# A change to a kernel

A Trainium2 kernel in Tile. Each change is traced through the code before it is run; then its result is given, and at the end why.

## The inputs

From the reference program:

~~~python
D_MODEL = 1024
BATCH = 1
SEQ = 256
DEPTH = 1
DEC_BATCH = 8
DEC_SEQ = 4
PAST_LEN = 2048
PAGE_SIZE = 128
D_CONV = D_MODEL // 2
CONV_WIDTH = 31
D_SSM = D_MODEL // 2
SSM_GROUP = 16
SSM_GROUPS = D_SSM // SSM_GROUP
SSM_STATE = 64
N_EXPERTS = 32
TOP_K = 4
D_FF = D_MODEL
SWIGLU_LIMIT = 7.0
SWIGLU_ALPHA = 1.702
DT_MIN = 1e-3
DT_MAX = 1e-1
LN_EPS = 1e-5
DN_ALPHA = (2 * DEPTH) ** 0.25
DN_BETA = (8 * DEPTH) ** -0.25
IN_COLS = 2 * D_CONV + D_SSM + 2 * D_MODEL
kernel_name = "gated_conv_s5_moe_decoder_step"
_first_inputs = setup_inputs
_narrow_inputs = setup_inputs
~~~

The reference program's inputs, by name, type and shape:

~~~text
x_prompt: float32 [1, 256, 1024]
x_sample: float32 [8, 4, 1024]
state_conv: float32 [1, 8, 30, 512]
state_ssm_re: float32 [1, 8, 32, 64]
state_ssm_im: float32 [1, 8, 32, 64]
c_prompt: float32 [1, 1024]
c_sample: float32 [8, 1024]
w_ada: float32 [1, 1024, 6144]
b_ada: float32 [1, 6144]
w_in: float32 [1, 1024, 3584]
b_in: float32 [1, 3584]
w_dw: float32 [1, 31, 512]
b_dw: float32 [1, 512]
conv_ln_g: float32 [1, 512]
conv_ln_b: float32 [1, 512]
w_pw: float32 [1, 512, 1024]
b_pw: float32 [1, 1024]
lam_re: float32 [1, 32, 64]
lam_im: float32 [1, 32, 64]
log_dt: float32 [1, 32]
b_re: float32 [1, 32, 64, 16]
b_im: float32 [1, 32, 64, 16]
c_re: float32 [1, 32, 16, 64]
c_im: float32 [1, 32, 16, 64]
d_skip: float32 [1, 32, 16]
w_sv: float32 [1, 512, 1024]
b_sv: float32 [1, 1024]
w_sg: float32 [1, 512, 1024]
b_sg: float32 [1, 1024]
w_out: float32 [1, 1024, 1024]
b_out: float32 [1, 1024]
ln1_g: float32 [1, 1024]
ln1_b: float32 [1, 1024]
w_router: float32 [1, 1024, 32]
b_router: float32 [1, 32]
w1: float32 [1, 32, 1024, 2048]
b1: float32 [1, 32, 2048]
w2: float32 [1, 32, 1024, 1024]
b2: float32 [1, 32, 1024]
ln2_g: float32 [1, 1024]
ln2_b: float32 [1, 1024]
~~~

## The kernel

This version passes the check below. Parts that the changes do not touch are left out, as marked.

~~~python
import concourse.bass as bass
from concourse import mybir
F32 = mybir.dt.float32
I32 = mybir.dt.int32
U32 = mybir.dt.uint32
BF16 = mybir.dt.bfloat16
F32R = mybir.dt.float32r
AF = mybir.ActivationFunctionType
ALU = mybir.AluOpType
PSUM = bass.MemoryType.PSUM
P = 128
LEAD, KEEP = 2, 4
ON = {"B00": "V", "B01": "V", "B20": "V", "B21": "V", "B31": "V", "C10": "V", "C11": "V", "C20": "V", "C21": "V", "C30":
      "V", "C31": "V", "C40": "V", "C41": "V", "H2": "G", "L11": "V", "M0": "G", "M1": "G", "M2": "G", "R00": "V", "R01": "G",
      "R11": "G", "R21": "G", "R31": "G", "T00": "V", "T01": "A", "T02": "V", "T03": "A", "T10": "V", "T11": "A", "T20": "V",
      "T21": "A", "T30": "V", "T32": "V", "U01": "A", "U02": "V", "U03": "V", "U11": "A", "U12": "V", "U22": "V", "U23": "V",
      "U30": "G", "U32": "V", "W0": "V", "W2": "V", "W4": "V", "a0": "G", "a2": "G", "b01": "V", "b02": "V", "b03": "V", "b11":
      "V", "b20": "V", "b21": "V", "b22": "V", "b23": "V", "b30": "G", "b32": "G", "b33": "V", "g2": "G", "l2": "G", "l5": "G",
      "l6": "G", "m5": "V", "m7": "V", "n31": "G", "n33": "G", "n51": "G", "o0": "V", "o2": "V", "o3": "V", "o6": "V", "o7": "V",
      "p2": "G", "p6": "G", "pw4": "V", "q10": "G", "q11": "G", "q12": "G", "q15": "G", "q2": "G", "q5": "G", "q9": "G", "s1":
      "G", "sg2": "G", "sv0": "G", "x0": "V", "x1": "V", "x2": "V", "x3": "V", "y00": "A", "y10": "A", "y12": "A", "y21": "V",
      "y22": "A", "y31": "V", "z0": "V", "z1": "V", "z2": "V", "z3": "V", "z4": "V", "z6": "V"}
ORDER = """C3 w0 C2 C0 W0 C1 s0 s1 w1 W1 s2 w2 W2 s3 U0 g0 U1 U3 U2 w3 m t C4 a0 D3 W3 S0 r m D1 S1 S2 L0 D1 R0 L1 R1 m m g1 R2 a1 T m
# ... lines 24 to 27 left out
MED = {"hh0": 0, "mg0": 0, "hh1": 1, "mg1": 1, "cb": 2, "mgh0": 2, "cs": 3, "mgh1": 3, "bb": 4, "H0": 4, "ge": 4, "sq": 4,
       "vh": 4, "xsq0": 4, "H1": 5, "yh": 5, "xa0": 5, "zs": 6, "rs": 6, "xa1": 6, "U": 7, "sv2": 7,
       "xsq1": 7, "b1m": 2, "v": 8, "hm0": 8, "scr": 7, "r4": 9, "yx": 9, "hm1": 9}
SBUF = 212 * 1024 - 4352
MAGIC = 12582912.0
TWO_PI = 6.283185
ALPHA = 2.0 ** 0.25
EPS = 1e-5
ENG = mybir.EngineType
NE = 32
NB = 9
TAIL = 0
NONE = 512
class Mem:
    def __init__(self, nc, size):
        nc.alloc_sbuf_tensor("sbuf", (P, size // 4), F32, side="right")
        self.nc, self.base, self.size, self.n = nc, nc.sbuf_top, size, 0
    def at(self, off, shape, dt, name):
        self.n += 1
        return self.nc.alloc_sbuf_tensor_at(f"{name}.{self.n}", list(shape), dt, offset=self.base + off)[:]
class Region:
    def __init__(self, mem, lo, hi):
        self.mem, self.lo, self.hi, self.tags = mem, lo, hi, {}
    def take(self, size):
        o = self.lo
        self.lo += -(-size // 32) * 32
        assert self.lo <= self.hi, (self.lo, self.hi)
        return o
    def reserve(self, tag, size, bufs=1):
        if tag not in self.tags:
            self.tags[tag] = [self.take(size) for _ in range(bufs)]
        return self.tags[tag]
    def tile(self, shape, dt, name, tag=None, bufs=1):
        size = 2 if dt == BF16 else 4
        for n in shape[1:]:
            size *= n
        o = self.reserve(tag or name, size, bufs)
        o.append(o.pop(0))
        return self.mem.at(o[-1], shape, dt, name)
class Slots:
    def __init__(self, mem, offs, words):
        self.mem, self.ready, self.words, self.held = mem, list(offs), words, {}
    def get(self, name, at=0):
        assert self.ready and name not in self.held, (name, list(self.held))
        self.held[name] = self.ready.pop(self.ready.index(at) if at else 0)
        return self.view(name, name)
    def view(self, name, new, lo=0, n=None):
        return self.mem.at(self.held[name] + 4 * lo, (P, n or self.words), F32, new)
    def free(self, *names):
        self.ready += [self.held.pop(n) for n in names]
def front(tc, A, O, cst, wr, mo, ms, fp, pm, hp, hl, h2, h2d, cm, posm, cnt, modd, rsc, b1h):
# ... lines 79 to 82 left out
    def psum(name, bufs=4, tag="mm"):
        return pm.tile([P, 512], F32, tag=tag, bufs=bufs, name=name)
    def tr(name):
        return psum(name, 3, "tr")
    def small(shape, name, dt=F32, r=fp):
        return r.tile(shape, dt, name)
    o = fp.take(2240)
    early, late = (Region(fp.mem, o, o + 2240) for _ in range(2))
    def med(name, shape=(4, 288), low=None):
        n = 1
        for d in shape:
            n *= d
        t = (ms.view(name, low) if low else ms.get(name, mo[MED[name]]))[:, 0:n]
        if len(shape) == 2:
            return t.rearrange("p (a b) -> p a b", a=shape[0])
        return t.rearrange("p (a b c) -> p a b c", a=shape[0], b=shape[1])
    def part(name, new, i, n):
        return ms.view(name, f"{new}{i}", 288 * n * i, 288 * n).rearrange("p (a b) -> p a b", a=n)
    def h512(name):
        return fp.tile([P, 512], F32, tag="sg", bufs=2, name=name)
    def split(x, hi, lo, e=nc.vector):
        nc.scalar.copy(hi.bitcast(F32R), x)
        e.tensor_tensor(lo.bitcast(F32R), x, hi, op=ALU.subtract)
    def on(key, least="V"):
        return {"V": V, "G": g, "A": nc.scalar}[ON.get(key, least)]
    def cp(key, out, in_, least="A"):
        e = on(key, least)
        (e.copy if e is nc.scalar else e.tensor_copy)(out, in_)
    def wsplit(name, x, half, k, e):
        hi = fp.tile([P, 1024], F32, tag="hi", bufs=3, name=f"{name}h{half}")
        lo = wr.view(name, f"{name}l{half}", 1024 * half, 1024)
        split(x[:, 1024 * half:1024 * half + 1024], hi, lo, e)
        return [y.rearrange("p (k n) -> p k n", k=k) for y in (hi, lo)]
    def mm3(out, w, x, ks=None, late=False):
        n = len(w)
        for k in ks or range(n):
            (wh, wl), (xh, xl) = ([a.bitcast(F32R) for a in p] for p in (w[k], x[k]))
            nc.tensor.matmul(out, wh, xh, start=k == 0, stop=False)
            nc.tensor.matmul(out, wh, xl, start=False, stop=False)
            if not late:
                nc.tensor.matmul(out, wl, xh, start=False, stop=k == n - 1)
        for k in range(n) if late else ():
            nc.tensor.matmul(out, w[k][1].bitcast(F32R), x[k][0].bitcast(F32R), start=False, stop=k == n - 1)
    def tp(out, in_):
        n = in_.shape[0]
        nc.tensor.transpose(out, in_, ident[0:n, 0:n])
    q = nc.scalar
    g = nc.gpsimd
    V = nc.vector
# ... lines 132 to 135 left out
    def load_ada0(k):
        wada.append(slot(f"wada0_{k}"))
        nc.sync.dma_start(wada[k], A["w_ada"][0, k * P:(k + 1) * P, 0:2048])
# ... lines 139 to 159 left out
    def vcol(n, j):
        return vt[:, off[n] + j:off[n] + j + 1]
    def vcols(n, k=8):
        return vt[:, off[n]:off[n] + k]
# ... lines 164 to 170 left out
    def mod_k(ps, k, w):
        for c in range(4):
            nc.tensor.matmul(ps[32 * c:32 * c + 32, :], cT[:, k, :], w[:, c * 512:c * 512 + 512],
                             start=k == 0, stop=k == 7, tile_position=(0, 32 * c))
    def mod_end(gi, m):
        pt = tr(f"tm{gi}")
        for i in range(4):
            tp(pt[:, i * P:i * P + P], m[:, i * P:i * P + P])
        o = small([P, 16, 9], f"md{gi}")
        tt(o.rearrange("p (c i) s -> p c i s", c=4), pt.rearrange("p (i c s) -> p c i s", i=4, c=4)[:, :, :, 0:9],
           vt[:, 16 * gi:16 * gi + 16].rearrange("p (c i) -> p c i", c=4).unsqueeze(3).to_broadcast([P, 4, 4, 9]), op=ALU.add)
        return o
# ... lines 183 to 199 left out
    def frac(x, tmp):
        V.tensor_scalar(tmp, x, MAGIC, None, op0=ALU.add)
        V.tensor_scalar(tmp, tmp, MAGIC, None, op0=ALU.subtract)
        tt(x, x, tmp, op=ALU.subtract)
# ... lines 204 to 237 left out
    def bc16(x):
        return x.unsqueeze(2).to_broadcast([P, 16, 16])
# ... lines 240 to 245 left out
    Q = [slot("Qre").rearrange("p (a s c) -> p a s c", a=16, s=4),
# ... lines 247 to 257 left out
    G = ((slice(0, 64), slice(0, 16)), (slice(64, 128), slice(16, 32)))
# ... lines 259 to 280 left out
    H = [med(f"H{i}", (16, 73)) for i in range(2)]
# ... lines 282 to 284 left out
    W = [slot(f"W{i}").rearrange("p (a q) -> p a q", a=16) for i in range(2)]
    def w_tr(n, ps):
        i, j = n // 4, n % 4
        for a in range(4):
            tp(ps[:, a * P:a * P + P], Q[i][:, 4 * j + a].rearrange("p s c -> p (s c)"))
        return n, ps
    def w_out(n, ps):
        i, j = n // 4, n % 4
        cp(f"W{n}", W[i][:, 4 * j:4 * j + 4], ps.rearrange("p (a q) -> p a q", a=4))
# ... lines 294 to 315 left out
    def weights():
        for nm in ORDER:
# ... lines 318 to 323 left out
            elif s == "q":
                yield nm, "w_in", 6 + j // 2, j % 2, 8
            elif s == "o" and j % 2 == 0:
                for n in ("sg", "sv"):
                    yield f"{n}{j}", f"w_{n}", j // 4, j // 2 % 2, 4
            elif s == "p" and j in (0, 2, 4, 6):
                yield f"pw{j}", "w_pw", j // 4, j // 2 % 2, 4
        for j in range(8):
            yield f"o{j}", "w_out", j // 2, j % 2, 8
    loads, nw, seen, md_n = [], 0, set(), 0
    for nm in ORDER:
        if nm == "m" and md_n % 9 < 8:
            loads.append((nw, 1, "w_ada", 8 + md_n // 9 * 8 + md_n % 9))
        md_n += nm == "m"
# ... lines 338 to 340 left out
    for i, (nm, n, b, *_) in enumerate(halves):
        if (n, b) not in seen:
            seen.add((n, b))
            loads.append((i - LEAD, 0, n, b))
# ... lines 345 to 347 left out
    def pump(n=None, b=None):
        while loads and (len(wr.ready) > KEEP or n and (n, b) not in loaded):
            m, i = loads.pop(0)
            t = loaded[m, i] = slot(f"{m}{i}")
            nc.sync.dma_start(t, A[m][i] if m != "w_ada" else A[m][0, i % 8 * P:(i % 8 + 1) * P, i // 8 * 2048:(i // 8 + 1) * 2048])
        return loaded.get((n, b))
    ws, todo, half = {}, iter(halves), {}
    def ahead(n=1):
        for _ in range(n):
            x = next(todo, None)
            if x:
                nm, n_, b, h, k = x
                ws[nm] = wsplit(f"{n_}{b}", pump(n_, b), h, k, on(nm, "G" if nm[0] in "po" else "V")) + [f"{n_}{b}"]
    def used(j):
        n = ws.pop(j)[2]
        half[n] = half.get(n, 0) + 1
        if half[n] == 2:
            wr.free(n)
# ... lines 366 to 369 left out
    for k in range(10):
        if k < 8:
# ... lines 372 to 375 left out
            else:
                e.tensor_scalar(x, x, md0[:, 8 + k, 0:1], md0[:, k, 0:1], op0=ALU.mult, op1=ALU.add)
        if k % 2 and k > 2:
            n = (k - 3) // 2
            split(hp[n], hh[n // 2][:, n % 2 * 2:n % 2 * 2 + 2], hl[n], on(f"M{n}"))
# ... lines 381 to 396 left out
    def proj(nm, x=hx, ps=None, ks=None):
        ps = ps or psum(f"z{nm}")
        h, l, _ = ws[nm]
        mm3(ps[:, 0:288], [(h[:, k], l[:, k]) for k in range(8)], x, ks, nm == "s0")
        if not ks or 7 in ks:
            used(nm)
        return ps[:, 0:288]
    ahead(3)
    cb = med("cb", (4, 286))
    cs = med("cs", (4, 8, 34))
# ... lines 407 to 412 left out
    U = med("U", (16, 72))
    X = {}
    def st_s(j):
        ps = proj(f"s{j}")
        nc.scalar.activation(zs[:, j], ps, AF.Identity, bias=vcol("b_in", 8 + j))
        ahead()
    def st_w(n):
        X[f"w{n}"] = [w_tr(i, tr(f"tW{i}")) for i in (2 * n, 2 * n + 1)]
    def st_W(n):
        for x in X[f"w{n}"]:
            w_out(*x)
        if n == 3:
            wr.free("Qre", "Qim")
    def st_C(k):
        make_cl(k)
        if k == 4:
            wr.free("pb")
            ms.free("s4a", "s4b")
    def st_U(r):
        for s in range(4):
            o = U.rearrange("p (j r) n -> p r j n", r=4)[32 * s:32 * s + 32, r]
            i_ = zs.rearrange("p j (n s) -> p s j n", s=4)[32 * r:32 * r + 32, s]
            cp(f"U{r}{s}", o, i_, "G" if s % 2 else "A")
    def st_g(j):
        pg = proj(f"g{j}")
        X["sg"] = h512(f"sgl{j}")[:, 0:288]
        nc.scalar.activation(X["sg"], pg, AF.Sigmoid, bias=vcol("b_in", 4 + j))
        ahead()
    def st_a(j):
        pa, sg = proj(f"a{j}"), X["sg"]
        V.scalar_tensor_tensor(cb[:, j, 30:286], pa[:, 0:256], vcol("b_in", j), sg[:, 0:256], op0=ALU.add, op1=ALU.mult)
        V.scalar_tensor_tensor(cs[:, j, :, 30:34], pa[:, 256:288].rearrange("p (s i) -> p s i", i=4), vcol("b_in", j),
                               sg[:, 256:288].rearrange("p (s i) -> p s i", i=4), op0=ALU.add, op1=ALU.mult)
        ahead()
    def st_e(_):
        g.dma_start(O["conv_s"], cs[:, :, :, 4:34])
        g.dma_start(O["conv_p"], cb[:, :, 256:286])
    v = []
    def vt_(j):
        if not v:
            v.append(med("v"))
        return v[0][:, j, 0:256] if isinstance(j, int) else v[0][:, j, 0:256]
    def conv2(j):
        V.tensor_scalar(vt_(j), cb[:, j, 0:256], wd[:, 0, j:j + 1], vcol("b_dw", j), op0=ALU.mult, op1=ALU.add)
        yield
        for k in range(1, 31):
            V.scalar_tensor_tensor(vt_(j), cb[:, j, k:k + 256], wd[:, k, j:j + 1], vt_(j), op0=ALU.mult, op1=ALU.add)
            yield
    def conv1(j, n):
        for k in range(31):
            t = fp.tile([P, n, 256], F32, tag="tap", bufs=2, name=f"tap{k}") if k else vt_(slice(j, j + n))
            for i in range(n):
                nc.scalar.activation(t[:, i], cb[:, j + i, k:k + 256], AF.Identity, scale=wd[:, k, j + i:j + i + 1],
                                     bias=0.0 if k else vcol("b_dw", j + i))
            if k:
                g.tensor_tensor(vt_(slice(j, j + n)), vt_(slice(j, j + n)), t, op=ALU.add)
            yield
    taps = {"D": (x for j in range(2) for x in conv2(j)), "A": conv1(2, 2)}
    def st_D(n):
        for _ in range(n):
            next(taps["D"], None)
    def st_A(n):
        for _ in range(n):
            next(taps["A"], None)
    vs = small([P, 4, 8, 4], "vs")
    def st_x(i):
        w = X[f"x{i}"] = slot(f"win{i}")
        t = w[:, 0:992].rearrange("p (s i k) -> p s i k", s=8, i=4)
        c = cs[:, i]
        c = bass.AP(tensor=c.tensor, offset=c.offset, ap=[c.ap[0], [34, 8], [1, 4], [1, 31]])
        w = wd[:, :, i].unsqueeze(1).unsqueeze(1).to_broadcast([P, 8, 4, 31])
        on(f"x{i}", "G").tensor_tensor(t, c, w, op=ALU.mult)
    def st_X(i):
        t = X[f"x{i}"][:, 0:992].rearrange("p (s i k) -> p s i k", s=8, i=4)
        V.tensor_reduce(vs[:, i], t, axis=mybir.AxisListType.X, op=ALU.add)
        wr.free(f"win{i}")
    gts = {}
    def gt(j):
        j = (j + 8) % 16
        if j // 6 not in gts:
            gts[j // 6] = slot(f"gt{j // 6}")
        return gts[j // 6][:, (j % 6) * 288:(j % 6) * 288 + 288]
    def st_q(j):
        ps = proj(f"q{j}")
        nc.scalar.activation(gt(j), ps, AF.Sigmoid, bias=vcol("b_in", 12 + j))
        ahead()
        X["gates"] = X.get("gates", 0) + 1
        if X["gates"] == 16:
            ms.free("hh0", "hh1")
    def st_m(_):
        next(steps)
    ssm = small([P, 2, 16, 8], "ssm")
    def st_S(n):
# ... lines 506 to 511 left out
        S = []
        for i in range(2):
            ps = psum(f"S{a0}_{i}")
            for a in range(na):
                nc.tensor.matmul(ps[:, a * 72:a * 72 + 72], W[i][:, a0 + a], U[:, a0 + a], start=True, stop=True)
            S.append(ps[:, 0:na * 72].rearrange("p (a n) -> p a n", a=na))
        sl = slice(a0, a0 + na)
# ... lines 519 to 526 left out
    def scan(i):
        wro = X["wro"]
        V.tensor_tensor_scan(wro[:, i * 1024:i * 1024 + 1024], X["r4"], wro[:, i * 1024:i * 1024 + 1024], 0.0, op0=ALU.mult, op1=ALU.add)
    after = (slice(1, 64), slice(0, 63)), (slice(72, 73), slice(63, 64))
    def st_r(_):
        X["r4"] = med("r4", (16, 64)).rearrange("p a n -> p (a n)")
        r4v = X["r4"].rearrange("p (a n) -> p a n", a=16)
        nc.scalar.copy(r4v, mag[:, 3].unsqueeze(2).to_broadcast([P, 16, 64]))
        g.memset(r4v[:, :, 0:1], 0.0)
# ... lines 536 to 572 left out
    def st_L(i):
        clt.append(slot(f"CL{i}").rearrange("p (a k c) -> p a k c", k=4, a=16))
        g.memset(clt[i], 0.0)
        for n, (rr, cc) in enumerate(G):
            cp(f"L{i}{n}", clt[i][rr, :, :, cc], cld[i][rr])
        if i:
            wr.free("CLd")
    def st_t(_):
        X["T"] = slot("T").rearrange("p (a q) -> p a q", a=16)
        g.memset(X["T"], 0.0)
        X["dg"] = h512("dg")[0:32].rearrange("p (a c) -> p a c", a=16)
        tt(X["dg"], ident[0:32, 0:32].unsqueeze(1).to_broadcast([32, 16, 32]), dsk.unsqueeze(2).to_broadcast([32, 16, 32]), op=ALU.mult)
    def st_T(_):
        ps, T, dg = psum("T"), X["T"], X["dg"]
        pv = ps.rearrange("p (j q) -> p j q", j=4)
        for j in range(4):
            for n in range(5):
                for r in range(4):
# ... lines 591 to 594 left out
                    elif n == 2:
                        nc.tensor.matmul(o[:, 0:32], ident[0:32, 0:32], dg[:, a], start=False, stop=True, **pos)
                    else:
                        nc.tensor.matmul(o[:, 32:P], bq[:, n - 3, a], clt[n - 3][:, a, 0:3].rearrange("p k c -> p (k c)"),
# ... lines 599 to 603 left out
    def st_y(r):
# ... lines 605 to 607 left out
        for j in range(4):
            a = 4 * j + r
            nc.tensor.matmul(ps[:, j], X["T"][:, a], U[:, a], start=True, stop=False)
            for i in range(2):
                nc.tensor.matmul(ps[:, j], clt[i][:, a].rearrange("p k c -> p (k c)"), H[i][:, a, 0:72], start=False, stop=i == 1)
# ... lines 613 to 637 left out
    def proj4(nm, j, x):
        h, l, _ = ws[f"{nm}{j - j % 2}"]
        c = slice(j % 2 * P, j % 2 * P + P)
        ps = psum(f"{nm}{j}")
        mm3(ps[:, 0:288], [(h[:, k, c], l[:, k, c]) for k in range(4)], x)
        if j % 2:
            used(f"{nm}{j - 1}")
            ahead()
        return ps[:, 0:288]
    def mg(j):
        return X["mg"][j][:, 0]
# ... lines 649 to 652 left out
    def st_M(_):
        g1c, a2, b2 = md[1][:, 0:8], md[2][:, 0:8], md[1][:, 8:16]
        X.update(g1c=g1c, a2=a2, b2=b2)
        g.tensor_tensor(gb, g1c, vcols("b_out").unsqueeze(2).to_broadcast(b9), op=ALU.mult)
        g.tensor_scalar(a2, a2, 1.0, None, op0=ALU.add)
        g.tensor_tensor(t9, a2, vcols("ln1_b").unsqueeze(2).to_broadcast(b9), op=ALU.mult)
        g.tensor_tensor(b2, b2, t9, op=ALU.add)
        g.tensor_tensor(a2, a2, vcols("ln1_g").unsqueeze(2).to_broadcast(b9), op=ALU.mult)
        g.tensor_scalar(lga[:, 0:8], vcols("ln1_g"), ALPHA, None, op0=ALU.mult)
        g.tensor_scalar(lga[:, 8:16], vcols("ln1_b"), ALPHA, None, op0=ALU.mult)
    def b84(x, h):
        return x[:, 4 * h:4 * h + 4, 1:9].unsqueeze(3).to_broadcast([P, 4, 8, 4])
    def smp(x):
        return x[:, :, 256:288].rearrange("p j (s i) -> p j s i", i=4)
# ... lines 667 to 681 left out
    def st_E(_):
        st_D(100)
        st_A(100)
        fp.tags["hi"].insert(0, min(fp.tags["tap"]))
        ms.free("cb", "cs")
        X["on512"] = small([P, P], "on512", r=late2)
        g.memset(X["on512"], 1.0 / 512.0)
        g.tensor_tensor(v[0][:, :, 256:288].rearrange("p j (s i) -> p j s i", i=4), vs,
                        vcols("b_dw", 4).unsqueeze(2).unsqueeze(3).to_broadcast([P, 4, 8, 4]), op=ALU.add)
# ... lines 691 to 704 left out
    M = (P, P, 32)
    lgt = small([P, 3, 32], "lgt", r=late)
    lgb = small([P, 3, 32], "lgb", r=late)
    def st_i(_):
        wrt = X["wrt"] = small([P, 8, 32], "wrt", r=late2)
        q.dma_start(wrt, A["w_router"][0].rearrange("(k p) e -> p k e", p=P))
        X["brt"] = small([P, 32], "brt", r=late)
        q.dma_start(X["brt"], A["b_router"].to_broadcast([P, 32]))
        X["tri"] = small([P, P], "tri", r=late2)
        q.dma_start(X["tri"], A["params"][:, 480:608])
    def st_I(_):
# ... lines 716 to 723 left out
        X["h2b"] = fp.tile([P, 2, 1024], F32, "h2b", "tab")
# ... lines 725 to 727 left out
    def st_h(i):
        m = M[i + 1]
        for h in range(2):
            ps = psum(f"h2b{i}_{h}")
            for k in range(4):
                nc.tensor.matmul(ps[0:m, k * P:k * P + P], X["bb"][i][:, 4 * h + k], ident, start=True, stop=True)
            nc.scalar.copy(X["h2b"][0:m, i, 512 * h:512 * h + 512], ps[0:m])
        ps = psum(f"lgb{i}")
        for k in range(8):
            nc.tensor.matmul(ps[0:m, 0:32], X["bb"][i][:, k], X["wrt"][:, k], start=k == 0, stop=k == 7)
        for t in (2,) if i else (0, 1):
            tt(lgb[0:m, t], ps[0:m, 0:32], X["brt"][0:m], op=ALU.add)
# ... lines 740 to 777 left out
    def st_k(_):
        ps = tr("g2")
        tp(ps[0:72, 0:P], md[2][:, 8:16].rearrange("p c s -> p (c s)"))
        g2 = h512("g2")[0:72, 0:P]
        nc.scalar.copy(g2, ps[0:72, 0:P])
        nc.sync.dma_start(modd.rearrange("s (c p) -> c s p", c=8), g2)
# ... lines 784 to 814 left out
    def mean_mm(j):
        nc.tensor.matmul(pmu[:, 0:288], on1k, xa[j // 4][:, j % 4], start=j == 0, stop=j == 7)
# ... lines 817 to 820 left out
    for j in range(8):
        ps = first[j][:, 0:288] if j < 3 else proj(f"o{j}", mp)
        ahead()
        xj = xa[j // 4][:, j % 4]
        V.scalar_tensor_tensor(xj[:, 0:256], ps[:, 0:256], g1c[:, j, 0:1], xj[:, 0:256], op0=ALU.mult, op1=ALU.add)
        ts = late.tile([P, 8, 4], F32, tag="ts", bufs=2, name=f"ts{j}")
# ... lines 827 to 839 left out
    def quads(ps, w, x, h, cols):
        for i in range(4):
            nc.tensor.matmul(ps[32 * i:32 * i + 32, cols], w[i], x[h][:, i, cols], start=h == 0, stop=h == 1, tile_position=(0, 32 * i))
# ... lines 843 to 858 left out
    for i, r in enumerate((cst["pm32"][:, 0:1], cst["pm32"])):
        for t in range(3):
            nc.tensor.matmul(ps[0:M[t], 96 + t:97 + t] if i == 0 else ps[0:M[t], 32 * t:32 * t + 32], ev[i][:, t * P:t * P + M[t]], r,
                             start=True, stop=True)
    nc.scalar.activation(rsc[:, 0:2], ps[:, 96:98], AF.Sqrt, bias=cst["eps"])
    nc.scalar.activation(rsc[0:32, 2:3], ps[0:32, 98:99], AF.Sqrt, bias=cst["eps"][0:32])
# ... lines 865 to 873 left out
    def to_rows(t, h):
        ps, m = psum(f"th{t}_{h}"), M[t]
        for i in range(4):
            tp(ps[0:m, i * P:i * P + P], hm[h][:, i, t * P:t * P + m])
        c = slice(512 * h, 512 * h + 512)
        V.scalar_tensor_tensor(h2[0:m, t, c], ps[0:m], rsc[0:m, t:t + 1], h2b[0:m, t // 2, c], op0=ALU.mult, op1=ALU.add)
# ... lines 880 to 896 left out
    to_rows(0, 1)
    nc.tensor.matmul(ps, tri, msk, start=True, stop=False)
    nc.tensor.matmul(ps[:, 1:3], ones[:, 0:1].to_broadcast([P, P]), msk[:, 0:1].to_broadcast([P, 2, 32]), start=False, stop=False)
    nc.tensor.matmul(ps[:, 2], ones[:, 0:1].to_broadcast([P, P]), msk[:, 1], start=False, stop=True)
    V.tensor_copy(cnt[32:33], ps[32:33, 2])
    V.scalar_tensor_tensor(posm, ps, 1.0, msk, op0=ALU.add, op1=ALU.mult)
# ... lines 903 to 920 left out
def moe(tc, sb, wring, pm, ident, iotaj, h2, h2d, h2off, cm, posm, cnt, b1s3, sel, place, acc, accs, w1, w2, tail, pre, ln_rows, first, final):
# ... lines 922 to 924 left out
    def at_(o, shape, name):
        return sb.mem.at(o, shape, F32, name)
    def bank(tag, name):
        return pm.tile([P, 512], F32, tag=tag, bufs=1, name=name)
    o_ac, o_g1, o_sg, o_ht, o_yp, o_y1, o_g, o_gst, o_ac2, o_atx, o_tab = (
        place[n] for n in ("acts", "g1", "sg", "ht", "ysp", "y1", "G", "gst", "acts2", "atx", "tab"))
    acts = [at_(o + 1024 * j, [P, 256], f"acts{2 * i + j}") for i, o in enumerate((o_ac, o_ac2, o_ac2 + 2048)) for j in range(2)]
    ats = [at_(o + 1024 * j, [P, 256], f"at{2 * i + j}") for i, o in enumerate((o_sg, o_atx)) for j in range(2)]
    gs, gsx = (at_(h2off + 4096 * i, [P, 1024], f"gs{i}") for i in range(2))
    ht, htx = at_(o_ht, [P, 8, P], "ht"), at_(h2off + 8192, [P, 8, P], "htx")
    tabs = [(t[:, 0:2], t[:, 2:3].bitcast(U32)) for t in (at_(o_tab + 32 * i, [P, 3], f"tab{i}") for i in range(5))]
    ysp = at_(o_yp, [P, 1024], "ysp")
    ysx = at_(o_y1, [P, 1024], "ysx")
    wt = {}
    b1v = b1s3.rearrange("p (u c n) -> p u c n", u=2, c=4)
    todo = [(e, i) for e in range(NE) for i in range(12)]
    at = (NE - 1) * 12 + TAIL
    todo[at:at] = [(NE, i) for i in range(len(tail))]
    def load(n):
        for e, i in todo[:n]:
            t = wring.get(f"w_{e}_{i}").rearrange("p (h d) -> p h d", h=2)
            if e == NE:
                tail[i](t)
            elif i < 8:
                nc.sync.dma_start(t.rearrange("p h d -> p (h d)"), w1[e, i * P:(i + 1) * P, :])
            else:
                nc.sync.dma_start(t, w2[e, (i - 8) * 2 * P:(i - 7) * 2 * P, :].rearrange("(h p) d -> p h d", p=P))
            wt.setdefault(e, []).append(t)
        del todo[:n]
    def done(e, ks):
        wring.free(*(f"w_{e}_{k}" for k in ks))
        load(len(ks))
    def onehot(e, lo=None, o=o_g):
        s = at_(o, [P, 3, P], f"S_{e}_{lo}")
        if lo is None:
            o, bc = s.rearrange("p t (n s) -> p t n s", n=2), [P, 3, 2, 64]
            i, x = iotaj[:, 0:64].unsqueeze(1).unsqueeze(2), posm[:, :, e:e + 2].unsqueeze(3)
        else:
            o, bc = s, [P, 3, P]
            i, x = iotaj[:, lo:lo + P].unsqueeze(1), posm[:, :, e:e + 1]
        nc.vector.tensor_tensor(o, i.to_broadcast(bc), x.to_broadcast(bc), op=ALU.is_equal)
        return s
    def lists(e, s, tab, pair):
        nm, n = f"_{e}_{pair}", 4 if pair else 2
        (tf, ti), ps = tab, pm.tile([P, 512], F32, tag="m", bufs=2, name=f"li_{e}_{pair}")
        for t in range(3):
            nc.tensor.matmul(ps[:, 0:n], s[:, t], cm[:, t].rearrange("p e c -> p (e c)")[:, 2 * e:2 * e + n], start=t == 0, stop=t == 2)
        nc.vector.tensor_scalar(tf[:, 0:1], ps[:, 1:2], float(NONE), None, op0=ALU.add)
        nc.vector.tensor_copy(ti, tf[:, 0:1])
        for i in range(2) if pair else ():
            nc.vector.tensor_copy(tf[64 * i:64 * i + 64, 1:2], ps[64 * i:64 * i + 64, 2 * i:2 * i + 1])
        if not pair:
            nc.vector.tensor_copy(tf[:, 1:2], ps[:, 0:1])
    def fetch(g, tab):
        nc.gpsimd.indirect_dma_start(out=g, out_offset=None, in_=h2d, in_offset=bass.IndirectOffsetOnAxis(ap=tab[1], axis=0),
                                     bounds_check=287, oob_is_err=False)
    def columns(nm, gs=gs):
        for h in range(2):
            tp = pm.tile([P, 4, P], F32, tag="m", bufs=2, name=f"gt{nm}_{h}")
            for i in range(4):
                nc.tensor.transpose(tp[:, i], gs[:, P * (4 * h + i):P * (4 * h + i) + P], ident)
            (nc.vector.tensor_copy if h else nc.scalar.copy)(ht[:, 4 * h:4 * h + 4], tp)
    def columns_x(nm, m):
        r = slice(64 * m, 64 * m + 64)
        tp = pm.tile([P, 8, 64], F32, tag="m", bufs=2, name=f"gt{nm}")
        for k in range(8):
            nc.tensor.transpose(tp[:, k], gsx[r, P * k:P * k + P], ident[r, r])
        nc.scalar.copy(htx[:, :, r], tp)
    def silu(nm, a, g, m=0):
        g1 = at_(o_g1 + 1024 * m, [P, 256], f"g1{nm}")
        nc.vector.tensor_scalar_min(g1, g[:, 0:256], 7.0)
        sg = at_(o_sg + 1024 * m, [P, 256], f"sg{nm}")
        nc.scalar.activation(sg, g1, AF.Sigmoid, scale=1.702)
        nc.vector.tensor_scalar(a, g[:, 256:512], -7.0, 7.0, op0=ALU.max, op1=ALU.min)
        nc.vector.scalar_tensor_tensor(a, a, 1.0, g1, op0=ALU.add, op1=ALU.mult)
        nc.vector.tensor_tensor(a, a, sg, op=ALU.mult)
    def ff1_mm(e, h, w, outs, fill={}):
        for c, (o, tp) in enumerate(outs):
            nc.tensor.matmul(o, sel[0:96, e:e + 1].to_broadcast([96, w]), b1v[0:96, :, c, :], start=True, stop=False, tile_position=tp)
        for k in range(8):
            if k in fill:
                fill[k]()
            wk = wt[e][k].rearrange("p u (c n) -> p c u n", c=4)
            for c, (o, tp) in enumerate(outs):
                nc.tensor.matmul(o, h[:, k], wk[:, c], start=False, stop=k == 7, tile_position=tp)
    def ff1(e, b, fill={}):
        gu = bank("ABC"[b and 1 + b % 2], f"gu_{e}_{b}")
        outs = [(gu[32 * c:32 * c + 32, :].rearrange("p (u n) -> p u n", u=2), (0, 32 * c)) for c in range(4)]
        h = htx[:, :, 32 * b - 64:32 * b - 32] if b > 1 else ht[:, :, 64 * (e % 2) + 32 * b:64 * (e % 2) + 32 * b + 32]
        ff1_mm(e, h, 32, outs, fill)
        silu(f"_{e}_{b}", acts[b], gu, b % 2)
    def act_tr(nm, bs, tag="D"):
        tp = bank(tag, f"at{nm}")
        for m, (a, t) in enumerate(bs):
            for h in range(2):
                o = 256 * m + 128 * h
                nc.tensor.transpose(tp[:, o:o + P], a[:, h * P:h * P + P], ident)
        for m, (a, t) in enumerate(bs):
            nc.scalar.copy(t, tp[:, 256 * m:256 * m + 256])
    def ff2(e, b, ys, r, fill={}):
        y = bank("CBA"[b and 1 + b % 2], f"y_{e}_{b}")
        at = ats[b if b < 2 else 2 + b % 2]
        for kt in range(8):
            if kt in fill:
                fill[kt]()
            c, h = kt // 2, kt % 2
            for q in range(4):
                nc.tensor.matmul(y[32 * q:32 * q + 32, 0:256], at[:, h * P + 32 * c:h * P + 32 * c + 32],
                                 wt[e][8 + c][:, h, 256 * q:256 * q + 256], start=kt == 0, stop=kt == 7, tile_position=(0, 32 * q))
        for q in range(4):
            i, s = slice(32 * q, 32 * q + 32), slice(256 * q, 256 * q + 256)
            if e + 1 == NE and b < 2:
                nc.vector.tensor_tensor(wt[NE][0][r:r + 32, 0, s], y[i, 0:256], wt[NE][1][i, 0, s], op=ALU.mult)
            (nc.vector.tensor_copy if q % 2 and b else nc.scalar.copy)(ys[r:r + 32, s], y[i, 0:256])
    def gates(o, nm, tab):
        g = at_(o, [P, 288], f"gst{nm}")
        nc.vector.tensor_scalar(g, iotaj[:, 0:288], tab[0][:, 0:1], tab[0][:, 1:2], op0=ALU.is_equal, op1=ALU.mult)
        return g
    def scatter(nm, gst, ys, gated=False):
        for t in range(2):
            for n in range(2):
                sc = pm.tile([P, 512], F32, tag="sc", bufs=2, name=f"sc{nm}_{t}_{n}")
                nc.tensor.matmul(sc, gst[:, t * P:t * P + P], ys[:, n * 512:n * 512 + 512], start=True, stop=True)
                a = acc[:, t, n * 512:n * 512 + 512]
                if gated:
                    u = at_(o_g1, [P, 512], f"u{nm}_{t}_{n}")
                    nc.vector.tensor_tensor(u, sc, wt[NE][1][:, 0, n * 512:n * 512 + 512], op=ALU.mult)
                    sc = u
                nc.vector.tensor_tensor(a, a, sc, op=ALU.add)
        ss = pm.tile([P, 512], F32, tag="sc", bufs=2, name=f"ss{nm}")
        for c in range(4):
            nc.tensor.matmul(ss[32 * c:32 * c + 32, 0:256], gst[:, 256:288], ys[:, c * 256:c * 256 + 256],
                             start=True, stop=True, tile_position=(0, 32 * c))
        ss = ss[:, 0:256]
        if gated:
            u = at_(o_atx, [P, 256], f"us{nm}")
            nc.vector.tensor_tensor(u, ss, wt[NE][1][:, 1, 256:512], op=ALU.mult)
            ss = u
        nc.vector.tensor_tensor(accs, accs, ss, op=ALU.add)
    def more(e, reg):
        nm, tab = f"_{e}_m", tabs[4]
        lists(e, onehot(e, 192), tab, 0)
        fetch(gsx, tab)
        def part(m):
            columns_x(f"{nm}{m}", m)
            gu = [bank("BC"[i], f"gu{nm}{m}_{i}") for i in range(2)]
            ff1_mm(e, htx[:, :, 64 * m:64 * m + 64], 64,
                   [(gu[c // 2][64 * (c % 2):64 * (c % 2) + 64, :].rearrange("p (u n) -> p u n", u=2), (0, 64 * (c % 2))) for c in range(4)])
            for i in range(2):
                silu(f"{nm}{m}_{i}", ats[2 + i], gu[i], i)
            act_tr(f"{nm}{m}", list(zip(ats[2:], ats[:2])))
            y = bank("B", f"y{nm}{m}")
            for kt in range(8):
                c, h = kt // 2, kt % 2
                for q in range(2):
                    nc.tensor.matmul(y[64 * q:64 * q + 64, :], ats[c // 2][:, h * P + 64 * (c % 2):h * P + 64 * (c % 2) + 64],
                                     wt[e][8 + c][:, h, 512 * q:512 * q + 512], start=kt == 0, stop=kt == 7, tile_position=(0, 64 * q))
            for q in range(2):
                nc.scalar.copy(ysx[64 * m:64 * m + 64, 512 * q:512 * q + 512], y[64 * q:64 * q + 64, :])
        part(0)
        with tc.If(reg > 256):
            part(1)
        scatter(nm, gates(o_atx, nm, tab), ysx, e + 1 == NE)
    def hint(e, reg, half, b):
        tc.mark_branch_hint_location(f"{half}{e}_{b}", hint=reg > 32 * b, engines=engs)
    def tokens(e):
        reg = nc.values_load(cnt[32:33, e:e + 1], engines=with_pool, min_val=0, max_val=288)
        hint(e, reg, "a", 1)
        return reg
    def rest(e, reg, half, f, b=1):
        with tc.If(reg > 32 * b, label=f"{half}{e}_{b}"):
            if b < 5:
                hint(e, reg, half, b + 1)
            end = f(b)
            if b < 5:
                rest(e, reg, half, f, b + 1)
            if end:
                end()
    def ph1(e, reg):
        def f(b):
            if b in (2, 4):
                columns_x(f"_{e}_{b}", b // 2 - 1)
            ff1(e, b)
            if b == 5:
                with tc.If(reg > 192):
                    more(e, reg)
        rest(e, reg, "a", f)
        hint(e, reg, "b", 1)
        ff1(e, 0, {5: lambda: act_tr(f"_{e}_1", [(acts[1], ats[1])])})
    def ph2(e, reg):
        def f(b):
            end, fill = None, {}
            if b == 2:
                nm = f"_{e}_x"
                gst = gates(o_g, nm, tabs[2 + e % 2])
                def end():
                    scatter(nm, gst, ysx, e + 1 >= NE)
            if b < 5:
                fill[4] = lambda: act_tr(f"_{e}_{b + 1}", [(acts[b + 1], ats[2 + (b + 1) % 2])])
            ff2(e, b, *((ysp, 64 * (e % 2) + 32) if b == 1 else (ysx, 32 * b - 64)), fill)
            return end
        rest(e, reg, "b", f)
        return None if e + 1 == NE else tokens(e + 1)
    steps = pre()
    load(len(wring.ready))
    def step(n=1):
        for _ in range(n):
            if "xa" in wring.held and next(steps, 0) == 0:
                load(1)
    with tc.manual_schedule(engines={ENG.PE, ENG.DVE, ENG.Activation, ENG.Pool}):
        s, sx = onehot(0, o=o_sg), onehot(0, 64)
        reg = tokens(0)
        for h in range(2):
            g = pm.tile([P, 512], F32, tag="m", bufs=2, name=f"ga{h}")
            for t in range(3):
                nc.tensor.matmul(g, s[:, t], h2[:, t, 512 * h:512 * h + 512], start=t == 0, stop=t == 2)
            (nc.vector.tensor_copy if h else nc.scalar.copy)(acc[:, 0, 512 * h:512 * h + 512], g)
        columns("_0", acc[:, 0])
        lists(0, s, tabs[0], 1)
        lists(0, sx, tabs[2], 0)
        for t in (accs, ysp[0:64], ysx, *acts[1:], acc, gsx, gs):
            nc.gpsimd.memset(t, 0.0)
        fetch(gsx, tabs[2])
        for e in range(NE):
            last, j = e + 1 == NE, e // 2
            if not last:
                s = onehot(e + 1, 64)
            ph1(e, reg)
            done(e, range(8))
            if e % 2 == 0 and e:
                scatter(f"_{e}", gst, ysp)
            if not last:
                lists(e + 1, s, tabs[2 + (e + 1) % 2], 0)
                fetch(gsx, tabs[2 + (e + 1) % 2])
            reg = ph2(e, reg)
            if e:
                step()
            if e == 1 or e and e % 2 == 0:
                gst = gates(o_gst, f"_{e}", tabs[j % 2])
            if e % 2 == 0 and e + 2 < NE:
                lists(e + 2, onehot(e + 2), tabs[(j + 1) % 2], 1)
                fetch(gs, tabs[(j + 1) % 2])
            if e == NE - 2:
                x, g = wt[NE]
                for t in range(2):
                    nc.gpsimd.tensor_tensor(acc[:, t], acc[:, t], g[:, 0], op=ALU.mult)
                    nc.gpsimd.tensor_tensor(acc[:, t], acc[:, t], x[:, t], op=ALU.add)
                nc.gpsimd.tensor_tensor(accs, accs, g[:, 1, 256:512], op=ALU.mult)
                nc.gpsimd.tensor_tensor(accs, accs, g[:, 1, 0:256], op=ALU.add)
            if last:
                nc.gpsimd.tensor_tensor(wt[NE][0][0:64, 0], ysp[0:64], wt[NE][1][0:64, 0], op=ALU.mult)
                ln_rows()
            act_tr(f"_{e}", [(acts[0], ats[0])])
            if last:
                nc.scalar.activation(at_(o_g, [P, 1], "sqrt"), ident[:, 0:1], AF.Sqrt)
                p1 = first("")
            elif e % 2:
                columns(f"_{e + 1}")
            ff2(e, 0, ysp, 64 * (e % 2))
            done(e, range(8, 12))
            if last:
                final("", p1, gst, wt[NE][0][:, 0], ysp, wt[NE][1])
            if e == 0:
                step(3)
                nc.gpsimd.memset(ysp[64:128], 0.0)
def kernel_body(tc, A, O, ring):
    nc = tc.nc
    mem = Mem(nc, SBUF)
    cp = Region(mem, 0, 33 * 1024 + 512)
    with tc.tile_pool(name="dram", bufs=1, space=bass.MemoryType.DRAM) as dr:
        cc = cp.tile([P, 480], F32, name="consts")
        nc.scalar.dma_start(cc, A["params"][:, 0:480])
        ones = cp.tile([P, 4], F32, name="ones")
        nc.vector.memset(ones, 1.0)
        eps = cp.tile([P, 1], F32, name="eps")
        nc.vector.memset(eps, EPS)
        cst = {"ident": cc[:, 0:128], "iota": cc[:, 128:448], "pm32": cc[:, 448:480], "ones": ones, "eps": eps, "lga": cp.tile([P, 16], F32, name="lga")}
        o = cp.take(12288)
        hp, hl = ([mem.at(o + 2304 * i, [P, 2, 288], F32, f"{n}{i}") for i in range(4)] for n in ("hp", "hl"))
        h2off = o
        h2 = mem.at(h2off, [P, 3, 1024], F32, "h2")
        cm = cp.tile([P, 3, 32, 2], F32, name="cm")
        comb = cm[:, :, :, 0]
        posm = cp.tile([P, 3, 32], F32, name="posm")
        cnt = cp.tile([P, 32], I32, name="cnt")
        sel = cp.tile([P, 32], BF16, name="sel")
        nc.vector.tensor_copy(sel, cc[:, 448:480])
        rsc = cp.tile([P, 3], F32, name="rsc")
        b1h = cp.tile([P, 2048], BF16, name="b1h")
        h2d = dr.tile([288, 1024], F32, name="h2d")
        modd = dr.tile([9, 1024], F32, name="modd")
        x1d = dr.tile([256, 1024], F32, name="x1d")
        xsd = dr.tile([P, 256], F32, name="xsd")
        wr = Slots(mem, [cp.take(0) + 8192 * i for i in range(ring)], 2048)
        o = cp.lo + 8192 * ring
        fp, sb = Region(mem, o, SBUF), Region(mem, o, SBUF)
        mo = [fp.take(4672) for _ in range(4)]
        fp.reserve("hi", 4096, 3)
        fp.reserve("tap", 2048, 2)
        m6 = [fp.take(4672) for _ in range(6)]
        mo += [m6[i] for i in (0, 4, 5, 1, 2, 3)]
        fp.reserve("tab", 8192)
        ms = Slots(mem, mo, 1168)
        with tc.tile_pool(name="fps", bufs=1, space=PSUM) as pm:
            with tc.manual_schedule(engines={ENG.PE, ENG.DVE, ENG.Activation, ENG.Pool}):
                xa, lga = front(tc, A, O, cst, wr, mo, ms, fp, pm, hp, hl, h2, h2d, cm, posm, cnt, modd, rsc, b1h)
        with tc.tile_pool(name="mps", bufs=1, space=PSUM) as pm:
            place = {}
            def put(end, **sizes):
                for n, size in sizes.items():
                    place[n] = sb.take(size)
                assert sb.lo <= end, (sb.lo, end)
                sb.lo = end
            wr.ready += [sb.take(8192) for _ in range((m6[4] - sb.lo) // 8192)]
            put(m6[4], acts=2048, accs=1024, G=1536)
            wr.ready.append(sb.take(8192))
            wr.get("xa", m6[4])
            put(m6[5] + 4672, gst=1152)
            put(SBUF, acts2=4096, atx=2048, acc=8192, ysp=4096, y1=4096, g1=2048, ht=4096, sg=2048, tab=160)
            acc = mem.at(place["acc"], [P, 2, 1024], F32, "acc")
            accs = mem.at(place["accs"], [P, 256], F32, "accs")
            b2s = mem.at(place["ysp"], [96, 1024], F32, "b2")[64:96]
            nc.gpsimd.dma_start(b2s, A["b2"][0])
            ident = cst["ident"]
            def pre():
                ps = pm.tile([P, 512], F32, tag="m", bufs=2, name="cbt")
                for t in range(3):
                    nc.tensor.transpose(ps[0:32, t * P:t * P + P], comb[:, t, :], ident)
                cbt = mem.at(place["sg"], [96, 288], F32, "cbts")[64:96]
                nc.scalar.copy(cbt, ps[0:32, 0:288])
                for t in range(2):
                    for n in range(2):
                        ps = pm.tile([P, 512], F32, tag="sc", bufs=2, name=f"b2_{t}_{n}")
                        nc.tensor.matmul(ps, cbt[:, t * P:t * P + P], b2s[:, n * 512:n * 512 + 512], start=True, stop=True)
                        a = acc[:, t, n * 512:n * 512 + 512]
                        nc.vector.tensor_tensor(a, a, ps, op=ALU.add)
                ps = pm.tile([P, 512], F32, tag="sc", bufs=2, name="b2_s")
                for c in range(4):
                    nc.tensor.matmul(ps[32 * c:32 * c + 32, 0:256], cbt[:, 256:288], b2s[:, c * 256:c * 256 + 256],
                                     start=True, stop=True, tile_position=(64, 32 * c))
                nc.vector.tensor_tensor(accs, accs, ps[:, 0:256], op=ALU.add)
                yield
                ps = pm.tile([P, 512], F32, tag="sc", bufs=2, name="rsb")
                dg = mem.at(place["G"], [P, 3, P], F32, "dg")
                for t in range(3):
                    m = P if t < 2 else 32
                    nc.vector.tensor_scalar(dg[0:m, t, 0:m], ident[0:m, 0:m], rsc[0:m, t:t + 1], None, op0=ALU.mult)
                    nc.tensor.matmul(ps[:, t * P:t * P + m], ones[0:m, 0:1].to_broadcast([m, P]), dg[0:m, t, 0:m], start=True, stop=True)
                for j in range(8):
                    x = xa[j // 4][:, j % 4]
                    nc.vector.tensor_tensor(x, x, ps[:, 0:288], op=ALU.mult)
                    nc.gpsimd.tensor_scalar(x, x, lga[:, j:j + 1], lga[:, 8 + j:9 + j], op0=ALU.mult, op1=ALU.add)
                yield
                ys = mem.at(place["acts2"], [P, 1024], F32, "x1s")
                for t in range(2):
                    for h in range(2):
                        ps = pm.tile([P, 512], F32, tag="m", bufs=2, name=f"tx{t}_{h}")
                        for i in range(4):
                            nc.tensor.transpose(ps[:, i * P:i * P + P], xa[h][:, i, t * P:t * P + P], ident)
                        nc.scalar.copy(ys[:, 512 * h:512 * h + 512], ps)
                    nc.scalar.dma_start(x1d[t * P:t * P + P], ys)
                    if t:
                        break
                    ps = pm.tile([P, 512], F32, tag="m", bufs=2, name="txs")
                    xs = mem.at(place["G"], [P, 256], F32, "x1ss")
                    for j in range(8):
                        c, i = j // 2, j % 2
                        nc.tensor.matmul(ps[32 * c:32 * c + 32, i * P:i * P + P], xa[j // 4][:, j % 4, 256:288], ident,
                                         start=True, stop=True, tile_position=(0, 32 * c))
                    nc.scalar.copy(xs, ps[:, 0:256])
                    nc.scalar.dma_start(xsd, xs)
                    yield
                wr.free("xa")
            def tail_x(t):
                nc.sync.dma_start(t, x1d.rearrange("(t p) d -> p t d", t=2))
            def tail_g(t):
                nc.sync.dma_start(t[:, 0], modd[0:1, 0:1024].to_broadcast([P, 1024]))
                nc.sync.dma_start(t[:, 1, 0:256], xsd)
                for c in range(4):
                    n = slice(256 * c, 256 * c + 256)
                    nc.sync.dma_start(t[32 * c:32 * c + 32, 1, 256:512], modd[1:9, n].unsqueeze(1).to_broadcast([8, 4, 256]))
                    for i, w in enumerate(("ln2_g", "ln2_b")):
                        nc.sync.dma_start(t[32 * c:32 * c + 32, 1, 512 + 256 * i:768 + 256 * i], A[w][:, n].to_broadcast([32, 256]))
            lnt = mem.at(h2off, [P, 2, 1024], F32, "lnt")
            yp = O["y_prompt"].rearrange("b (t p) d -> p (b t) d", p=P)
            H = [slice(0, 512), slice(512, 1024)]
            def ln_rows():
                for i, n in enumerate(("ln2_g", "ln2_b")):
                    nc.sync.dma_start(lnt[:, i], A[n].to_broadcast([P, 1024]))
            def psum(name, tag):
                return pm.tile([P, 512], F32, tag=tag, bufs=1 + (len(tag) > 1), name=name)
            def first(nm):
                p1 = [psum(f"s1{h}{nm}", "AB"[h]) for h in range(2)]
                for h in range(2):
                    nc.tensor.matmul(p1[h], ident, acc[:, 1, H[h]], start=True, stop=False)
                return p1
            def final(nm, p1, gst, ysg, ys, g):
                V = nc.vector
                m4 = mem.at(place["G"], [P, 4, 32], F32, "m4")
                sts = [mem.at(place["y1"] + 64 * t, [P, 2, 6], F32, f"fst{t}") for t in range(2)]
                mvs = [mem.at(place["y1"] + 128 + 32 * t, [P, 4], F32, f"fmv{t}") for t in range(3)]
                sq = mem.at(place["y1"] + 256, [P, 16], F32, "fsq")
                u = mem.at(place["g1"], [P, 256], F32, "ul")
                def share(t, h, ps, first=True):
                    nc.tensor.matmul(ps, gst[:, t * P:t * P + P], ysg[:, H[h]], start=first, stop=True)
                def rstd(mv, var):
                    nc.scalar.activation(mv[:, 2:3], var, AF.Sqrt, bias=eps)
                    return lambda: V.reciprocal(mv[:, 2:3], mv[:, 2:3])
                def norm(out, s, mv, gg, bb):
                    V.scalar_tensor_tensor(out, s, mv[:, 0:1], gg, op0=ALU.subtract, op1=ALU.mult)
                    V.scalar_tensor_tensor(out, out, mv[:, 2:3], bb, op0=ALU.mult, op1=ALU.add)
                def norm_p(out, s, mv, gg, bb, first=True):
                    if first:
                        V.tensor_scalar(mv[:, 3:4], mv[:, 0:1], mv[:, 2:3], -1.0, op0=ALU.mult, op1=ALU.mult)
                    nc.scalar.activation(out, s, AF.Identity, bias=mv[:, 3:4], scale=mv[:, 2:3])
                    nc.gpsimd.tensor_tensor(out, out, gg, op=ALU.mult)
                    nc.gpsimd.tensor_tensor(out, out, bb, op=ALU.add)
                p0 = [psum(f"s0{h}{nm}", "sc") for h in range(2)]
                for h in range(2):
                    share(0, h, p0[h])
                ss = psum(f"ss{nm}", "D")
                for c in range(4):
                    nc.tensor.matmul(ss[32 * c:32 * c + 32, 0:256], gst[:, 256:288], ys[:, c * 256:c * 256 + 256],
                                     start=True, stop=True, tile_position=(0, 32 * c))
                for h in range(2):
                    share(1, h, p1[h], False)
                V.tensor_scalar(m4, cst["pm32"].unsqueeze(1).to_broadcast([P, 4, 32]), 0.25, None, op0=ALU.mult)
                m4 = m4.rearrange("p c n -> p (c n)")
                for h in range(2):
                    V.tensor_tensor(acc[:, 0, H[h]], acc[:, 0, H[h]], p0[h], op=ALU.add)
                    V.bn_stats(sts[0][:, h], acc[:, 0, H[h]])
                V.bn_aggr(mvs[0][:, 0:2], sts[0])
                r0 = rstd(mvs[0], mvs[0][:, 1:2])
                V.tensor_tensor(u, ss[:, 0:256], g[:, 1, 256:512], op=ALU.mult)
                r0()
                for h in range(2):
                    norm_p(acc[:, 0, H[h]], acc[:, 0, H[h]], mvs[0], lnt[:, 0, H[h]], lnt[:, 1, H[h]], h == 0)
                V.tensor_tensor(accs, accs, u, op=ALU.add)
                V.bn_stats(sq[:, 0:6], accs)
                V.bn_aggr(sq[:, 8:10], sq[:, 0:6])
                mm = psum(f"fm{nm}", "sc")
                nc.tensor.matmul(mm[:, 0:1], m4, sq[:, 8:9], start=True, stop=True)
                V.bn_stats(sts[1][:, 0], p1[0])
                mv = mvs[2]
# ... lines 1369 to 1374 left out
                mm = psum(f"fv{nm}", "sc")
                nc.tensor.matmul(mm[:, 0:1], m4, sq[:, 11:12], start=True, stop=True)
                r1()
                r2 = rstd(mv, mm[:, 0:1])
# ... lines 1379 to 1387 left out
_RAW = ['x_prompt', 'x_sample', 'w_ada', 'w_router', 'b_router',
        'w1', 'b1', 'w2', 'b2', 'ln2_g', 'ln2_b']
_OUT = [('y_prompt', (1, 256, 1024)), ('y_sample', (128, 256)), ('states', (128, 2, 16, 9)),
        ('conv_s', (128, 4, 8, 30)), ('conv_p', (128, 4, 30))]
_RING = 12
def _layout(I):
    import numpy as np
    f = np.float32
    def cols(v):
        return v.reshape(-1, 128).T
    def gp(v):
        return v.reshape(16, 128).T
# ... lines 1400 to 1403 left out
    parts = [np.eye(128), np.broadcast_to(np.arange(320), (128, 320)), np.tile(np.eye(32), (4, 1)),
             np.triu(np.ones((128, 128)), 1),
             c.T.reshape(8, 128, 9).transpose(1, 0, 2).reshape(128, 72),
             gp(I['lam_re'][0]), gp(I['lam_im'][0]), gp(np.repeat(I['log_dt'][0], 64)), np.tile(I['d_skip'][0].reshape(16, 32).T, (4, 1))]
# ... lines 1408 to 1415 left out
    L = {n: I[n] for n in _RAW}
# ... lines 1417 to 1424 left out
def _unlayout(R):
    import numpy as np
    st = R['states'].reshape(2, 64, 2, 16, 9).transpose(2, 4, 3, 0, 1).reshape(2, 9, 32, 64)
    cs = R['conv_s'].transpose(2, 3, 1, 0).reshape(1, 8, 30, 512)
    cp = R['conv_p'].transpose(2, 1, 0).reshape(1, 1, 30, 512)
    c = np.ascontiguousarray
    return (R['y_prompt'], c(R['y_sample'].reshape(4, 8, 4, 256).transpose(1, 2, 0, 3)).reshape(8, 4, 1024), c(cp), c(st[0:1, 0:1]), c(st[1:2, 0:1]), c(cs), c(st[0:1, 1:]), c(st[1:2, 1:]))
def kernel(**inputs):
# ... lines 1433 to 1438 left out
    for name, a in _layout({n: np.asarray(v) for n, v in inputs.items()}).items():
        arrays[f"in_{name}_dram"] = a
        A[name] = nc.dram_tensor(f"in_{name}_dram", a.shape, mybir.dt.from_np(a.dtype), kind="ExternalInput").ap()
    for name, shape in _OUT:
        O[name] = nc.dram_tensor(f"out_{name}_dram", shape, F32, kind="ExternalOutput").ap()
# ... lines 1444 to 1448 left out
~~~

## The check

Each version is built for the chip and then run in the instruction-level simulator with its race detector on. The run must end, and the outputs must be finite and agree with the reference within bounds. A version can fail by a data race, a semaphore race, a deadlock, NaN or inf, wrong values, a read of memory that it has not written, or a refusal by the build. The simulator fills memory that was never written with NaN and refuses most reads of bytes that still belong to an earlier tile. Tile gives a tile its slot at its first write; tiles of one tag take their slots in the order in which the code first writes them, while other ready work may be reordered; a deadlock over slots is found when the kernel is built.

## Change 1, to the kernel above

~~~diff
--- before.py
+++ after.py
@@ -1145,25 +1145,30 @@
         for t in (accs, ysp[0:64], ysx, *acts[1:], acc, gsx, gs):
             nc.gpsimd.memset(t, 0.0)
         fetch(gsx, tabs[2])
+        ahead, sp, s = True, onehot(2, o=o_y1), onehot(1, 64)
         for e in range(NE):
             last, j = e + 1 == NE, e // 2
+            if ahead:
+                lists(e + 2, sp, tabs[(j + 1) % 2], 1)
+                fetch(gs, tabs[(j + 1) % 2])
             if not last:
-                s = onehot(e + 1, 64)
+                lists(e + 1, s, tabs[2 + (e + 1) % 2], 0)
             ph1(e, reg)
             done(e, range(8))
             if e % 2 == 0 and e:
                 scatter(f"_{e}", gst, ysp)
             if not last:
-                lists(e + 1, s, tabs[2 + (e + 1) % 2], 0)
                 fetch(gsx, tabs[2 + (e + 1) % 2])
             reg = ph2(e, reg)
             if e:
                 step()
             if e == 1 or e and e % 2 == 0:
                 gst = gates(o_gst, f"_{e}", tabs[j % 2])
-            if e % 2 == 0 and e + 2 < NE:
-                lists(e + 2, onehot(e + 2), tabs[(j + 1) % 2], 1)
-                fetch(gs, tabs[(j + 1) % 2])
+            ahead = e % 2 and e + 3 < NE
+            if ahead:
+                sp = onehot(e + 3, o=o_y1)
+            if e + 2 < NE:
+                s = onehot(e + 2, 64)
             if e == NE - 2:
                 x, g = wt[NE]
                 for t in range(2):
~~~

### Trace

1. The diff, hunk by hunk.
- Before the loop: `sp = onehot(2, o=o_y1)` writes a [P, 3, 128] fp32 one-hot at `place["y1"]`, and `s = onehot(1, 64)` writes one at `o_g`. `ahead` starts True.
- Loop top: `lists(e + 2, sp, tabs[(j + 1) % 2], 1)` and `fetch(gs, ...)` move here under `ahead`. PSUM tag "m", SBUF `gs`.
- `lists(e + 1, s, tabs[2 + (e + 1) % 2], 0)` moves ahead of `ph1`; its `fetch(gsx, ...)` stays.
- After `gates`: `sp = onehot(e + 3, o=o_y1)` for odd e with e + 3 < 32, and `s = onehot(e + 2, 64)` at `o_g`.

2. Pair tables. At e = 0, j = 0, `tabs[1]` gets pair 2,3, and `gates(o_gst, ..., tabs[0])` at e = 1 reads pair 0,1. At the top of e = 2, j = 1, `lists(4, sp, tabs[0], 1)` overwrites `tabs[0]`, last read at e = 1. `gates` at e = 2 reads `tabs[1]`. At e = 16, j = 8, the write goes to `tabs[1]` and `gates` reads `tabs[0]`, filled at e = 14 for pair 16,17. The last `ahead` is e = 27 (30 < 32), giving pair 30,31 at e = 28. The indices agree.

3. `gs`. `fetch(gs)` at the top of even e follows `columns(f"_{e + 1}")` of the previous odd trip, which reads the older pair. The next `columns` comes at e + 1. At e = 0 the earlier call is `columns("_0", acc[:, 0])`, and the `gs` memset precedes the fetch. Program order is sound.

4. Single tables. `lists(e + 1, ...)` writes `tabs[2 + (e + 1) % 2]`, `ph2(e)` reads `tabs[2 + e % 2]`, and `more` uses `tabs[4]`. These are distinct buffers.

5. Does anything overwrite `s` at `o_g` before its read? It is written late in trip e and read at the top of e + 1. Between lie `act_tr`, `columns`, `ff2` and, at e = 0, `step(3)`. That call runs `pre()`, whose `dg` and `xs` sit at `place["G"]`. At e = 0 the order is: `s = onehot(2, 64)` at `o_g`, then `if e == 0: step(3)`. The second step writes `dg = mem.at(place["G"], [P, 3, P], F32, "dg")`, diagonal blocks over the 1536 bytes (block 2 only [0:32, 0:32]). The third writes `xs` [P, 256] over bytes 0 to 1023 by `nc.scalar.copy(xs, ps[:, 0:256])`. The guard `"xa" in wring.held` holds, since `wr.free("xa")` comes only in the fourth step, at e = 1.

6. The top of e = 1 then runs `lists(2, s, tabs[2], 0)`, whose matmuls read `s[:, t]` under the name `S_2_64`. Those bytes were last written under `x1ss` and `dg`. This happens on every input. In the old code `s = onehot(e + 1, 64)` stood at the loop top, after `step(3)`, so the one-hot was fresh. The read now finds another tensor's data.

7. Is there an earlier fault at `o_y1`? `ysx = at_(o_y1, [P, 1024], "ysx")` is zeroed by the memset loop before the loop starts. `onehot(2, o=o_y1)` then writes bytes 0 to 1535 under a new name `S_2_None`, and `lists` reads it at once at e = 0, which is a valid read. `ysx` is read only by `scatter(nm, gst, ysx, ...)` under `reg > 64`. There `ff2` rewrites rows `32 * b - 64` onward, 32 per block, while the matmul reads all 128 rows. With 288 tokens times 4 over 32 experts the mean count is 36. If expert 0 has 65 to 160 tokens, some rows of `ysx` columns 0 to 383 still belong to `S_2_None`, and the read is stale already at e = 0. That is the same kind of fault, dependent on routing.

8. How is step 6 reported? `alloc_sbuf_tensor_at` gives aliased tensors under separate names. Aliases at `o_g` are ordered by address if the builder tracks bytes. Whether it does so under `manual_schedule` is not printed, and the Trainium skill does not say. If ordered, the matmul waits for the scalar copy into `xs` and reads foreign bytes, and the simulator refuses it. If the simulator applied no ownership to these tensors, the values of `xs` and `dg` would form `tf[:, 0:1]`. Expert 2's overflow indices would then be garbage. They affect outputs only when expert 2 exceeds 64 tokens.

9. Remaining places. The added operations are vector `is_equal` on SBUF fp32 with the same shapes. 1536 bytes fit within the 4096 of `y1`, so nothing new is allocated. Tag "m" keeps `bufs=2`, and each `lists` tile is consumed at once by vector reads, so no slot cycle forms. At e = 29, `s = onehot(31, 64)` is read at e = 30, and no `step` writes `G` after e = 0. The body of `final` is partly left out, and it runs after these points.

10. Weighing. The certain fault is the read of `S_2_64` at the top of e = 1, after `pre()` has overwritten `place["G"]` with `dg` and `x1ss`. The `ysx` read of step 7 is possible and of the same kind. The forecast is a refused read of bytes that hold another tile's data. A pass remains possible only if ownership is not enforced for these aliases and no expert reaches the overflow path badly.

Verdict before the run: it reads memory that it has not written, or goes out of bounds (chance of passing: 14 in 100).

### Result

The version read memory that it had not written, or went out of bounds.

~~~text
RuntimeError: Attempt to read data for sbuf tensor S_2_64.423_3954 (id: 429) accessed memory that's potentially conflicting with
  - x1ss.431_4068 (line 47, 
~~~

## Trying a fix

Steps 5 and 6 found this: the cut message names reader `S_2_64` and owner `x1ss`, both at `place["G"]`. One repair uses bytes idle from `ph2` to the next `lists`; `o_atx` is. Step 7's `ysx` overlap is mended likewise, with `sp` at `o_g1`, idle between `silu` calls.

~~~diff
--- before.py
+++ after.py
@@ -1146,5 +1146,5 @@
             nc.gpsimd.memset(t, 0.0)
         fetch(gsx, tabs[2])
-        ahead, sp, s = True, onehot(2, o=o_y1), onehot(1, 64)
+        ahead, sp, s = True, onehot(2, o=o_g1), onehot(1, 64)
         for e in range(NE):
             last, j = e + 1 == NE, e // 2
@@ -1167,7 +1167,7 @@
             ahead = e % 2 and e + 3 < NE
             if ahead:
-                sp = onehot(e + 3, o=o_y1)
+                sp = onehot(e + 3, o=o_g1)
             if e + 2 < NE:
-                s = onehot(e + 2, 64)
+                s = onehot(e + 2, 64, o=o_atx)
             if e == NE - 2:
                 x, g = wt[NE]
~~~

Each one-hot takes 1536 of 2048 bytes. `step(3)` touches neither `g1` nor `atx`. Both one-hots are read before `ph1` writes `g1` or `more` writes `ats[2:]`, and later reads there follow fresh full writes. `ysx` keeps its zeroed rows. The initial `s` at `o_g` is read before `step(3)`. The remaining risk is a fault in the moved fetches or in ordering across the conditional blocks, which looks small. Chance of passing: 86 in 100.

The patched version passed the check.

The run confirms that the patched version passes the check; it was not run on a chip. The `o_atx` edit cures the reported fault. The `o_g1` edits were not tested alone. The forecast's "moved fetches" is wrong: change 1 moves one, `fetch(gs, ...)`, and leaves `fetch(gsx, ...)`. No part of the change is given up. The line for `s` could also stand below `step(3)`, still at `o_g`, built later in the trip.

## Why change 1 failed

The rule is the check's refusal of bytes held by another tensor; the aliasing comes from the code's placement at fixed offsets. `step(3)` also stands in the passing kernel, where `s = onehot(e + 1, 64)` at the loop top came after it and was fresh when read.

By the code, a chip would build expert 2's overflow indices and gates partly from `xs` and `dg` values. That gives wrong outputs when expert 2 has more than 64 tokens (not run).

The trace in hindsight. Steps 5 and 6 decided it. Two clauses beside them are inexact. Step 6 says that the bytes of `S_2_64` were last written under `x1ss` and `dg`, but in the third block only [0:32, 0:32] was overwritten, as step 5 says. Step 7 says that `ysx` is read only by `scatter(nm, gst, ysx, ...)` under `reg > 64`, but `more` also scatters `ysx`, above 192 tokens, and writes only rows 0 to 63 when the count is at most 256. Neither changes the verdict.

The message settles the doubt of step 8 about ownership: the simulator enforces ownership on the aliased tensors from `mem.at`. It reported a conflicting read, not a race.

The `ysx` read of step 7 would have come earlier, at e = 0, and was not reported. Expert 0 likely had at most 64 tokens. Whether a later expert would meet that read is not shown: the patched version moves `sp` off `o_y1`, so its pass says nothing of it.

To carry over. When a producer is hoisted into the previous loop trip in a kernel that places several tensors over the same bytes by hand, list every write to any of those bytes between the new write and its read, including deferred generator steps such as `step(3)` that run on one trip only.
